# A change to a kernel

A Trainium2 kernel in raw Bass. Each change is traced through the code before it is run; then its result is given, and at the end why.

## The inputs

From the reference program:

~~~python
D_MODEL = 1024
BATCH = 1
SEQ = 256
DEPTH = 1
CHUNK = 64
D_CONV = 512
CONV_WIDTH = 31
N_HEADS = 8
HEAD_DIM = 64
D_ATTN = N_HEADS * HEAD_DIM
D_MIX = D_CONV + D_ATTN
Q_BLOCK = 128
D_FF = 2816
EPS = 1e-6
N_IN = 2 * D_CONV + 3 * D_ATTN + N_HEADS
DEPTH_2 = 2
PLE_DIM = 256
N_A_LAYERS = DEPTH_2 // 2
N_B_LAYERS = DEPTH_2 - N_A_LAYERS
GDN_HEADS = 8
GDN_HEAD_DIM = 128
GDN_WIDTH = GDN_HEADS * GDN_HEAD_DIM
CONV_WIDTH_2 = 4
GDN_CHUNK = 64
SB_HEADS = 8
SB_HEAD_DIM = 128
SB_WIDTH = SB_HEADS * SB_HEAD_DIM
SB_BLOCK = 128
FFN_HIDDEN = -(-8 * D_MODEL // (3 * 256)) * 256
_drawn_inputs = setup_inputs
def setup_inputs(seed=0):
    out = dict(first_inputs(seed))
    for name, value in second_inputs(seed + 1).items():
        if name != "x":
            out[name + "_2"] = value
    return out
def setup_inputs(seed=0):
    import zlib
    import numpy as np
    out = dict(_drawn_inputs(seed))
    spreads = {}
    factors = {'conv_ln_b': 4.036,
     'ffn2_norm': 3.006,
     'ln_mix_2': 3.091,
     'ln_ffn_2': 3.456,
     'ln_ple_2': 8.0,
     'gdn_norm_2': 5.851,
     'kv_norm_2': 5.529,
     'k_norm_2': 8.0,
     'sb_q_norm_2': 8.0}
    for name, (base, spread) in spreads.items():
        noise = np.random.default_rng([zlib.crc32(name.encode()), seed]).standard_normal(out[name].shape)
        drawn = base * np.exp(spread * noise) if base else spread * noise
        out[name] = __import__('jax').numpy.asarray(drawn.astype(out[name].dtype))
    for name, factor in factors.items():
        out[name] = (out[name] * factor).astype(out[name].dtype)
    return out
~~~

## The kernel

This version passes the check below. Parts that the changes do not touch are left out, as marked.

~~~python
from contextlib import ExitStack
import math
import concourse.bass as bass
from concourse import mybir
F32 = mybir.dt.float32
F32R = mybir.dt.float32r
ALU = mybir.AluOpType
ACT = mybir.ActivationFunctionType
AX_X = mybir.AxisListType.X
P = 128
EPS = 1e-6
BIG = 1e30
def build_program(nc, a, out):
    SEQ, D = a["x"].shape[1:]
    NT = SEQ // P
    KD = D // P
    KF = a["ffn1_w2"].shape[1] // P
    NBLK = KF // 2
    DC = a["conv_b"].shape[1]
    CT = DC // P
    TAPS = a["conv_w"].shape[1]
    PAD = TAPS - 1
    H1 = a["forget_b"].shape[1]
    D1 = DC // H1
    H2 = a["gdn_a_log_2"].shape[1]
    HG = H2 // 4
    W4 = a["gdn_conv_2"].shape[1]
    PAD4 = W4 - 1
# ... lines 29 to 35 stand in the diff
    BESIDE = NBLK - 2
    def stream_gate_up(name, w, ple=None):
        first[name] = len(slots)
# ... lines 39 to 78 left out
    wide_slots = {n: (KF if n[:4] == "down" else KD) // 2 for n in WIDE}
    NORM = [a["ffn1_norm"][0], a["mix_norm"][0], a["ffn2_norm"][0], a["final_norm"], a["ln_mix_2"][0],
            a["ln_ffn_2"][0], a["ln_ple_2"][0], a["kv_norm_2"], a["ln_mix_2"][1], a["ln_ffn_2"][1],
# ... lines 82 to 91 stand in the diff
        made = {}
        def sem(name):
            if name not in made:
                made[name] = ctx.enter_context(nc.semaphore(name))
            return made[name]
# ... lines 97 to 102 left out
        def did(name):
            return sem(next(engine for engine, names in ONCE.items() if name in names))
# ... lines 105 to 107 left out
        bank = [ctx.enter_context(nc.psum_tensor(f"bank{i}", [P, 512], F32)) for i in range(8)]
# ... lines 109 to 112 left out
        X = sb("X", [P, NT, D])
        xs = sb("xs", [P, NT, D])
        with ExitStack() as lent:
            core_hi, core_lo = (lent.enter_context(nc.sbuf_tensor(n, [P, KD * SEQ], F32)) for n in ("core_hi", "core_lo"))
        xThi = sb("xThi", [P, KD, SEQ], F32R)
        xTlo = sb("xTlo", [P, KD, SEQ], F32R)
        gain = [sb(f"gain{i}", [P, D]) for i in range(2)]
        ident = sb("ident", [P, P])
        ones = sb("ones", [P, P])
        upto = sb("upto", [P, P])
        sumsq = sb("sumsq", [P, 2 * len(NORM), 2])
        meansq = sb("meansq", [P, 2 * len(NORM)])
        rstd = sb("rstd", [P, 2 * len(NORM)])
# ... lines 126 to 134 stand in the diff
        narrow_m = sb("narrow_m", [P, KD, 2, H1], F32R)
        narrow_g = sb("narrow_g", [P, KD, 2, 2 * H2], F32R)
        fold_m = sb("fold_m", [2 * H1, H1])
        fold_g = sb("fold_g", [4 * H2, 2 * H2])
        a_log = sb("a_log", [P, H2])
# ... lines 140 to 146 stand in the diff
                got += [phase.enter_context(nc.sbuf_tensor(n, s, d)) for n, s, d in always]
                for specs in turns:
                    with ExitStack() as turn:
                        got += [turn.enter_context(nc.sbuf_tensor(n, s, d)) for n, s, d in specs]
# ... lines 151 to 162 stand in the diff
            ("gs", [P, CT, SEQ], F32), ("y", [P, CT, SEQ], F32),
            ("a_nat", [P, NT, DC], F32), ("ln_row", [P, 3, DC], F32),
            ("qz", [P, H1, SEQ], F32), ("kz", [P, H1, SEQ], F32), ("v1", [P, NT, DC], F32),
            ("mask1", [P, P], F32), ("mask_r", [P, P], F32R), ("ident_r", [P, P], F32R), ("diag", [P, CT * PE_TAPS, P], F32),
            ("p2", [P, 2, 384], F32), ("pT1", [P, 2, 384], F32), ("yA", [P, NT, DC], F32),
            ("y_nat", [P, NT, DC], F32), ("flT", [2 * H1, SEQ], F32),
# ... lines 169 to 207 left out
        VN, VNE, R2, TQ = (vn, v0[0]), (vne, v0[1]), (dg, dec), units(flat["u4"], HG)
        o2 = xs
        G_, GL, ROWA, ROWQ, COL, CKS, CQS, CVN, BETA, TMP = range(10)
        raw_in = [sem(f"raw_in{i}") for i in range(RAW)]
        w_hi, w_half, w_lo, w_used = sem("w_hi"), sem("w_half"), sem("w_lo"), sem("w_used")
        def out_bank(t, h):
# ... lines 214 to 225 stand in the diff
                        for i in range(1, ahead(x)))
        def half_split(w):
            return (w_half, HALVED.index(w) + 1) if w in HALVED else (w_lo, split_done(w))
        def piece_in(w, k):
            return sem(f"first_in{PIECES * w + k}")
        def turn(name):
            return TURN.index(name)
        def turned_in(name, t, b=1):
# ... lines 234 to 239 stand in the diff
            return 2 * (n - (n > 8)) + t + 1
        def block_of(f, j):
            return NBLK * f + j
# ... lines 243 to 253 left out
        block = ctx.enter_context(nc.Block())
        @block.sync
# ... lines 256 to 264 stand in the diff
                sp.dma_start(dt_bias[:], a["gdn_dt_bias_2"][0].partition_broadcast(P)).then_inc(done, 16)
                sp.dma_start(head_gain[:, GDNG, :], a["gdn_norm_2"][0].partition_broadcast(P)).then_inc(done, 16)
                sp.dma_start(head_gain[:, KG, :], a["k_norm_2"].partition_broadcast(P)).then_inc(done, 16)
                sp.dma_start(head_gain[:, QG, :], a["sb_q_norm_2"][0].partition_broadcast(P)).then_inc(done, 16)
                sp.dma_start(narrow[:, :, 0:H1], a["w_in"][0].rearrange("(k p) n -> p k n", p=P)[:, :, 5 * 512:])\
                    .then_inc(done, 16)
# ... lines 271 to 285 stand in the diff
                    if w == up_slot(2 + i, 4):
                        if i:
                            sp.wait_ge(sem("p_T"), 1)
                        for t in range(NT):
                            sp.dma_start(p_in[:, t, :], a["p_2"][i, 0, t * P:(t + 1) * P, :]).then_inc(sem("p_in"), 16)
                if w == RAW:
                    load_consts()
                if w == first["mix"] + 8:
                    sp.wait_ge(w_used, first["mix"])
                    for i, name in enumerate(("conv_ln_g", "conv_ln_b", "out_norm_conv")):
                        sp.dma_start(ln_row[:, i, :], a[name][0].partition_broadcast(P)).then_inc(sem("m_rows"), 16)
                if w - RAW in rows_out:
                    n = block_of(*rows_out[w - RAW])
                    sp.wait_ge(sem("ffn_blk"), n + 1)
                    if n >= 2:
                        sp.wait_ge(*read(n - 2))
                    sp.dma_start(hdram[n % 2], hblk[:, n % 2]).then_inc(wrote(n)[0], 16)
                if w - RAW in cols_in:
                    n = block_of(*cols_in[w - RAW])
                    sp.wait_ge(*wrote(n))
                    if n >= 2:
                        sp.wait_ge(sem("ffn_lo"), n - 1)
# ... lines 308 to 310 left out
                if w >= RAW:
                    sp.wait_ge(w_lo, split_done(w - RAW))
                dst = raw[w % RAW]
                for (kind, k), src in pieces:
# ... lines 315 to 318 left out
                    sp.dma_start(view, src).then_inc(piece_in(w, k) if w < FIRST else raw_in[w % RAW], 16)
            for t in range(NT):
                for b in range(2):
                    c = slice(b * 512, (b + 1) * 512)
                    sp.wait_ge(sem("x_ready"), added(len(WIDE) - 1, t, b))
                    sp.dma_start(out[0, t * P:(t + 1) * P, c], X[:, t, c]).then_inc(sem("stored"), 16)
            sp.wait_ge(sem("stored"), 2 * 16 * NT)
        def wait_wide(eng, m, t, b):
# ... lines 327 to 330 left out
            else:
                eng.wait_ge(w_used, first[WIDE[m]] + wide_slots[WIDE[m]])
# ... lines 333 to 335 left out
        def _(act):
# ... lines 337 to 342 left out
            def split(n):
                while split_to[0] < min(n, NSLOT):
                    w = split_to[0]
                    act.wait_ge(raw_in[w % RAW], arrived[w])
                    if w >= SPLIT:
                        act.wait_ge(w_used, w - SPLIT + 1)
                    act.activation(whi[w % SPLIT][:], raw[w % RAW][:], ACT.Copy).then_inc(w_hi, 1)
                    split_to[0] += 1
# ... lines 351 to 365 stand in the diff
                    return
                for b in range(2):
                    c = slice(b * 512, (b + 1) * 512)
                    if b:
                        act.wait_ge(ready, value)
                    ins = act.activation(junk[:, c], X[:, t, c], ACT.Square, scale=1.0 / ROOT_D, accum_out=sumsq[:, 2 * n + t, b:b + 1])
                ins.then_inc(sem("norm_ss"), 1)
            def turn_hi(name, t, dst=None, halves=range(2)):
                dst = dst or xThi
                for b in halves:
                    act.wait_ge(sem("turn_T"), 4 * turn(name) + 2 * t + b + 1)
                    act.activation(dst[:, 4 * b:4 * b + 4, t * P:(t + 1) * P],
                                   bank[4 + b][:].rearrange("p (k c) -> p k c", k=4),
                                   ACT.Copy).then_inc(sem("turn_hi"), 1)
            def norm(n, m, follows, dst=None, before=None):
                if n == 2:
                    split(first[follows] + 2)
                for t in range(NT):
                    if before:
                        before(t)
                    if n == FINAL + 1:
                        norm_sum(n, t, sem("final_g"), t + 1)
                    elif n != 8:
                        norm_sum(n, t, sem("x_ready"), added(m, t))
# ... lines 390 to 394 left out
            def ffn(f):
                def hidden_hi(j):
                    n = block_of(f, j)
                    act.wait_ge(*read(n))
                    act.activation(hidden_tiles(hThi, j), hraw[:, n % 2].rearrange("p b (m q) -> p m b q", m=4),
                                   ACT.Copy).then_inc(sem("ffn_hi"), 1)
                for j in range(NBLK):
# ... lines 402 to 417 left out
                    for t in range(NT):
                        if t == 0:
                            act.wait_ge(sem("ffn_mm0"), NBLK * f + j + 1)
                        else:
                            split(s + 1 + SPLIT)
                            act.wait_ge(w_used, s + 2)
# ... lines 424 to 427 left out
                        act.activation(hnat[:, j % 2, t, :], bank[2 * (j % 2) + t][:, 0:256], ACT.Silu,
                                       scale=1.0 if f else rstd[:, t:t + 1]).then_inc(sem("ffn_silu"), 1)
# ... lines 430 to 432 left out
                    if f == 0 and j == 4:
                        act.wait_ge(sem("consts_in"), 16 * N_LOADS)
                        act.activation(narrow_m[:, :, 0, :], narrow[:, :, 0:H1], ACT.Copy)
                        act.activation(narrow_g[:, :, 0, :], narrow[:, :, H1:], ACT.Copy).then_inc(did("narrow_hi"), 1)
# ... lines 437 to 440 left out
            def mixer1():
                s = first["mix"]
                split(s + 1 + SPLIT)
                act.wait_ge(w_used, s + 2)
                for t in range(NT):
                    ins = act.activation(a_nat[:, t, :], bank[t][:], ACT.Copy)
                ins.then_inc(did("m_a"), 1)
                act.wait_ge(*once("m_flx"))
                act.activation(flT[:], bank[6][0:2 * H1, 0:SEQ], ACT.Copy).then_inc(did("m_flT"), 1)
                def diagonals(taps):
# ... lines 451 to 457 stand in the diff
                diagonals(range(PE_TAPS // 2)).then_inc(did("m_diag0"), 1)
                split(s + 3 + SPLIT)
                act.wait_ge(w_used, s + 4)
# ... lines 461 to 478 left out
                act.activation(cumx[:, :, :, D1], z6[:, :, :, 0], ACT.Copy).then_inc(did("m_cum_in"), 1)
# ... lines 480 to 482 left out
                diagonals(range(PE_TAPS // 2, PE_TAPS)).then_inc(did("m_diag1"), 1)
# ... lines 484 to 552 left out
            def mixer2():
# ... lines 554 to 630 left out
                for q in range(UNITS):
                    t, g = q // HG, q % HG
                    act.wait_ge(sem("g_vn"), q + 1)
                    for h in range(4):
                        ins = act.activation(bv[:, t, (4 * g + h) * P:(4 * g + h + 1) * P], bank[4 + q][:, h * P:(h + 1) * P], ACT.Copy,
                                             scale=vec[:, BETA, t, 4 * g + h:4 * g + h + 1])
# ... lines 637 to 672 left out
                        act.activation(gate_s[:, t, h * 512:(h + 1) * 512], out_bank(t, h)[:], ACT.Sigmoid).then_inc(sem("gate_s"), 1)
                return gate
            def mixer3(gate):
# ... lines 676 to 728 left out
                act.wait_ge(w_used, s + 8)
# ... lines 730 to 734 left out
                act.wait_ge(w_used, s + 10)
# ... lines 736 to 741 left out
                act.wait_ge(w_used, s + 12)
# ... lines 743 to 754 left out
                turn_hi("sb", 0, halves=(1,))
                split(last_group("sb_out") + SPLIT)
                turn_hi("sb", 1)
            def piece_hi(w, k):
# ... lines 759 to 782 stand in the diff
            mixer1()
            norm(2, 1, "up1")
            ffn(1)
            split(last_group("down1") + SPLIT)
            norm(4, 2, "gdn", before=lambda t: norm_sum(FINAL, t, sem("x_ready"), added(2, t)))
# ... lines 788 to 915 left out
        def _(dve):
# ... lines 917 to 922 left out
            def split(n):
                while split_to[0] < min(n, NSLOT):
                    w = split_to[0]
                    dve.wait_ge(w_hi, split_done(w))
                    if w in HALVED:
                        c = slice(0, SLOT // 2)
                        dve.tensor_tensor(wlo[w % SPLIT][:, c], raw[w % RAW][:, c], whi[w % SPLIT][:, c].bitcast(F32),
                                          ALU.subtract).then_inc(w_half, 1)
                    c = slice(SLOT // 2 if w in HALVED else 0, SLOT)
                    dve.tensor_tensor(wlo[w % SPLIT][:, c], raw[w % RAW][:, c], whi[w % SPLIT][:, c].bitcast(F32),
                                      ALU.subtract).then_inc(w_lo, 1)
                    split_to[0] += 1
            def norm_scale(n, t):
                if n == 8:
                    dve.wait_ge(sem("turn_T"), 4 * turn("n7") + 2 * t + 2)
# ... lines 938 to 944 stand in the diff
                    part = slice(b * 512, (b + 1) * 512)
                    dve.scalar_tensor_tensor(out=xs[:, t, part], in0=X[:, t, part], scalar=rstd[:, c:c + 1], in1=gain[n % 2][:, part],
                                             op0=ALU.mult, op1=ALU.mult).then_inc(sem("turn_in"), 1)
            def turn_lo(name, t, hi=None, lo=None):
                hi, lo = hi or xThi, lo or xTlo
                for b in range(2):
                    dve.wait_ge(sem("turn_hi"), 4 * turn(name) + 2 * t + b + 1)
                    part = (slice(None), slice(4 * b, 4 * b + 4), slice(t * P, (t + 1) * P))
                    dve.tensor_tensor(lo[part], bank[4 + b][:].rearrange("p (k c) -> p k c", k=4),
                                      hi[part].bitcast(F32), ALU.subtract).then_inc(sem("turn_lo"), 1)
# ... lines 955 to 966 left out
            def residual(name, scale):
                m = WIDE.index(name)
                def add(t):
                    for h in range(2):
                        wait_wide(dve, m, t, h)
                        dve.scalar_tensor_tensor(
                            out=X[:, t, h * 512:(h + 1) * 512], in0=out_bank(t, h)[:], scalar=scale,
                            in1=X[:, t, h * 512:(h + 1) * 512], op0=ALU.mult, op1=ALU.add).then_inc(sem("x_ready"), 1)
                split(last_group(name) + SPLIT)
                return add
            def ffn(f):
# ... lines 978 to 982 left out
                def hidden_blocks(j):
# ... lines 984 to 987 left out
                    dve.transpose(hblk[:, n % 2].rearrange("p i (m q) -> p m i q", m=4),
                                  hnat[:, j % 2].rearrange("p t (k i q) -> p (t k) i q", k=2, i=4)).then_inc(sem("ffn_blk"), 1)
                for j in range(NBLK):
                    s = up_slot(f, j)
                    if f >= 2 and j == BESIDE - 2:
                        dve.wait_ge(sem("p_hi"), f - 1)
                        dve.tensor_tensor(pTlo[:].rearrange("p k t -> p (k t)"), bank[6][:],
                                          pThi[:].rearrange("p k t -> p (k t)").bitcast(F32), ALU.subtract).then_inc(sem("p_lo"), 1)
# ... lines 996 to 999 left out
                    for t in range(NT):
# ... lines 1001 to 1004 left out
                        if f:
                            dve.tensor_tensor(h, h, up, ALU.mult).then_inc(sem("ffn_h"), 1)
                        else:
                            dve.scalar_tensor_tensor(out=h, in0=up, scalar=rstd[:, t:t + 1], in1=h,
                                                     op0=ALU.mult, op1=ALU.mult).then_inc(sem("ffn_h"), 1)
# ... lines 1010 to 1016 left out
                hidden_lo(NBLK - 2)
                split(first[f"down{f}"] + SPLIT + 4)
# ... lines 1019 to 1027 stand in the diff
                   .then_inc(did("narrow_lo"), 1)
            def mixer1():
                s = first["mix"]
                taps = [0]
                def convolve(n):
                    for k in range(taps[0], min(taps[0] + n, TAPS - PE_TAPS)):
# ... lines 1034 to 1043 stand in the diff
                split(s + 3 + SPLIT)
                dve.wait_ge(*once("m_sig"))
                dve.wait_ge(*once("m_zero_u"))
# ... lines 1047 to 1113 left out
            def mixer2():
# ... lines 1115 to 1142 left out
                def paired(q):
                    dve.wait_ge(sem("g_AQ"), q + 1)
                    dve.tensor_tensor(U[q], A_[q], pair[:].unsqueeze(1).broadcast_to([P, 4, P]), ALU.mult).then_inc(sem("i_pair"), 1)
                def unit_diagonal(q):
                    dve.wait_ge(sem("i_pair"), q + 1)
                    dve.tensor_tensor(U[q], U[q], ident[:].unsqueeze(1).broadcast_to([P, 4, P]), ALU.add).then_inc(sem("i_one"), 1)
                def first_T(q):
# ... lines 1150 to 1158 left out
                for b in range(6):
                    split(s + 2 * b + 1 + SPLIT)
                    if b == 5:
# ... lines 1162 to 1168 left out
                        step(dve.tensor_tensor(vec[:, COL], lk, vec[:, G_], ALU.subtract))
                        dve.tensor_tensor(vec[:, CVN], vec[:, COL], vec[:, GL], ALU.add)
                        dve.tensor_tensor(vec[:, ROWA], vec[:, TMP], lk, ALU.add).then_inc(did("g_vec"), 1)
                    dve.wait_ge(sem("g_u"), b + 1)
                    if b:
# ... lines 1174 to 1180 stand in the diff
                                dve.wait_ge(sem("g_conv"), 4 * (W4 * b + k - 1) + c + 1)
                                ins = dve.scalar_tensor_tensor(out=y4[:, c, :], in0=src, scalar=w, in1=y4[:, c, :],
                                                               op0=ALU.mult, op1=ALU.add)
# ... lines 1184 to 1195 left out
                dve.wait_ge(w_used, s + 14)
# ... lines 1197 to 1206 left out
                for l in range(1, 6):
                    b, n = 2 ** l, UNITS * (l - 1)
                    for q in range(UNITS):
                        dve.wait_ge(sem("i_Y"), n + q + 1)
                        dve.tensor_tensor(Y[q].rearrange("p (h i j) -> p h i j", h=4, j=b),
                                          bank[q][:].rearrange("p (h i j) -> p h i j", h=4, j=2 * b)[:, :, :, 0:b],
                                          lvl[:, l - 1, :].rearrange("p (i j) -> p i j", j=b).unsqueeze(1).broadcast_to([P, 4, 64 // b, b]),
                                          ALU.mult).then_inc(sem("i_Y_in"), 1)
# ... lines 1215 to 1256 left out
                            ins.then_inc(sem("turn_in"), 1)
# ... lines 1258 to 1280 left out
                        dve.wait_ge(sem("gate_s"), 4 * i + 2 * t + b + 1)
# ... lines 1282 to 1292 left out
                        dve.wait_ge(sem("turn_T"), 4 * turn("n8") + 4)
# ... lines 1294 to 1298 left out
            def mixer3(add):
# ... lines 1300 to 1305 left out
                def softplus(heads):
                    for h in heads:
# ... lines 1308 to 1310 left out
                        dve.tensor_tensor(sab[:, h, :], sab[:, h, :], smask[:], ALU.mult).then_inc(sem("sb_sp"), 1)
# ... lines 1312 to 1314 left out
                dve.scalar_tensor_tensor(out=head_gain[:, QG, :], in0=head_gain[:, QG, :], scalar=P ** -0.5, in1=head_gain[:, KG, :],
                                         op0=ALU.mult, op1=ALU.mult).then_inc(did("s_qg"), 1)
# ... lines 1317 to 1338 left out
                turn_lo("sb", 0)
                split(s + 12 + SPLIT)
                turn_lo("sb", 1)
            def piece_lo(w, k):
# ... lines 1343 to 1374 stand in the diff
            mixer1()
            add = residual("mix_out", 1.0)
            norm(2, "up1", before=add)
            ffn(1)
            add = residual("down1", 0.5)
            def final_norm(t):
# ... lines 1381 to 1387 stand in the diff
                c = 2 * FINAL + t
                dve.tensor_scalar(X[:, t, :], xs[:, t, :], rstd[:, c:c + 1], None, ALU.mult).then_inc(sem("final_x"), 1)
            norm(4, "gdn", before=final_norm)
# ... lines 1391 to 1403 left out
        def _(pe):
# ... lines 1405 to 1413 left out
            def rows(w, t, src, k0, nk, psums, begins, ends, only=None, by_bank=None, between=None):
# ... lines 1415 to 1417 left out
                for n, (k, c) in enumerate(order):
# ... lines 1419 to 1422 left out
                    at = (k * len(psums) + c) * 512
# ... lines 1424 to 1428 left out
            def turn_T(name, t, halves=range(2)):
# ... lines 1430 to 1433 left out
                        pe.wait_ge(sem("turn_lo"), before)
# ... lines 1435 to 1437 left out
                    ins.then_inc(sem("turn_T"), 1)
            def turned(name, t, b=1):
                pe.wait_ge(sem("turn_lo"), 4 * turn(name) + 2 * t + b + 1)
# ... lines 1441 to 1488 left out
            def block_cols(s, src, banks, k_ready=None, halfway=None):
                tiles = [slice(0, SEQ)] if k_ready is None else [slice(t * P, (t + 1) * P) for t in range(NT)]
                for t, tok in enumerate(tiles):
                    for h in range(2):
# ... lines 1493 to 1498 left out
                        for k in range(4):
                            for c in range(4):
                                at = k * 512 + c * P
# ... lines 1502 to 1519 left out
            def tile_ready(name, turn_too=True):
                def ready(t, b):
                    if t and b == 0 and turn_too:
                        turn_T(name, t)
                    turned(name, t, b)
                return ready
            def ffn(f):
                def first_blocks():
                    s, name = up_slot(f, 0), turn_of_up[f]
                    def part(i, t):
# ... lines 1530 to 1537 left out
                        if t:
                            ins.then_inc(w_used, 1)
                        elif i % 2:
                            ins.then_inc(sem("ffn_mm0"), 1)
# ... lines 1542 to 1549 left out
                for j in range(2 if f else 0, NBLK):
# ... lines 1551 to 1553 left out
                        if (h, t) == (0, 1):
                            ple_product(f - 2, 1)
                    if f == 0 and j == 0:
# ... lines 1557 to 1563 stand in the diff
                        p_turn(f - 2)
                    if f == 0 and j == 2:
                        setup()
                def ready(i):
                    if i == 0:
                        if f == 0:
                            pe.wait_ge(*once("m_tap"))
                        pe.wait_ge(sem("ffn_h"), 2 * (NBLK * f + NBLK - 2) + 2)
                    pe.wait_ge(sem("ffn_lo"), NBLK * f + i + 1)
# ... lines 1573 to 1585 stand in the diff
                block_rows(s, xT, [bank[0], bank[1]], k_ready=tile_ready("n1", False), tilewise=True,
                           inside=lambda: turn_T("n1", 1))
                pe.wait_ge(sem("x_ready"), added(0, 1))
# ... lines 1589 to 1599 left out
                folded(bank[6], SEQ, flT, fold_m, H1).then_inc(did("m_fl"), 1)
# ... lines 1601 to 1626 left out
                def conv_tap(n):
                    k, t = n // NT, n % NT
                    at = TAPS - PE_TAPS + k + t * P
# ... lines 1630 to 1700 left out
                block_rows(s, xT, [bank[0], bank[1]], k_ready=tile_ready("n4"), tilewise=True)
# ... lines 1702 to 1819 left out
                pe.wait_ge(sem("p_in"), 32 * (i + 1))
# ... lines 1821 to 1833 left out
            def mixer3():
# ... lines 1835 to 1840 left out
                            pe.wait_ge(sem("turn_lo"), 4 * turn("n8") + 4)
# ... lines 1842 to 1868 left out
                def part(i, t):
# ... lines 1870 to 1914 left out
                def ready(i, t):
                    if (i, t) == (0, 0):
                        pe.wait_ge(sem("sb_o_in"), 3)
                    if (i, t) == (1, 0):
                        turn_T("sb", 0, (1,))
                    if (i, t) == (2, 0):
                        turn_T("sb", 1)
                    if i % 2 == 0:
                        turned("sb", t, i // 2)
# ... lines 1924 to 1960 stand in the diff
            mixer2()
            wide("gdn_out", xT, None, next_turn("n5"), ready_t=one_tile_first("gdn"))
            wide("down2", hT, ffn(2), next_turn("n6"))
            wide("ple_g0", xT, None, next_turn("n7"), ready_t=one_tile_first("n6"))
            wide("sb_out", xT, None, next_turn("n9"), ready_t=mixer3())
# ... lines 1966 to 1987 left out
~~~

## The check

Each version is built for the chip and then run in the instruction-level simulator with its race detector on. The run must end, and the outputs must be finite and agree with the reference within bounds. A version can fail by a data race, a semaphore race, a deadlock, NaN or inf, wrong values, a read of memory that it has not written, or a refusal by the build. The simulator fills memory that was never written with NaN and refuses most reads of bytes that still belong to an earlier tile.

## Change 1, to the kernel above

~~~diff
--- before.py
+++ after.py
@@ -29,7 +29,7 @@
     QKV = 3 * H2
     PLE = a["p_2"].shape[3]
     RAW, SPLIT = 4, 4
-    WARM = 11
+    WARM = 14
     PE_TAPS = 6
     SLOT = 4 * 512
     slots, first = [], {}
@@ -82,10 +82,10 @@
             a["ln_ple_2"][1]]
     FINAL = 3
     ROOT_D = math.isqrt(D)
-    gain_before = {"up0": [0], "mix": [1], "up1": [2], "gdn": [3, 4], "up2": [5], "ple_p0": [6],
+    gain_before = {"mix": [1], "up1": [2], "gdn": [3, 4], "up2": [5], "ple_p0": [6],
                    "kv": [7, 8], "up3": [9], "ple_p1": [10]}
-    TURN = ["n0", "n1", "n2", "n4", "gdn", "n5", "n6", "n7", "n8", "sb", "n9", "n10"]
-    turn_of_up = ["n0", "n2", "n5", "n9"]
+    TURN = ["n1", "n2", "n4", "gdn", "n5", "n6", "n7", "n8", "sb", "n9", "n10"]
+    turn_of_up = [None, "n2", "n5", "n9"]
     with ExitStack() as ctx:
         def sb(name, shape, dt=F32):
             return ctx.enter_context(nc.sbuf_tensor(name, shape, dt))
@@ -126,9 +126,9 @@
         final_sq = sb("final_sq", [P, NT])
         eps_col = sb("eps_col", [P, 1])
         half = sb("half", [P, 16])
-        chan = sb("chan", [P, CT])
-        tap = sb("tap", [P, CT, TAPS])
-        tap4 = sb("tap4", [P, QKV, W4])
+        tap = sb("tap", [P, TAPS + 1, CT])
+        chan = tap[:, TAPS]
+        tap4 = sb("tap4", [P, W4, QKV])
         attn_gain = sb("attn_gain", [P, DC])
         forget_b = sb("forget_b", [P, H1])
         narrow = sb("narrow", [P, KD, 24])
@@ -140,7 +140,8 @@
         dt_bias = sb("dt_bias", [P, H2])
         head_gain = sb("head_gain", [P, 3, P])
         GDNG, KG, QG = range(3)
-        sb("level", [P, 40])
+        gain_col = sb("gain_col", [P, KD])
+        sb("level", [P, 32])
         def region(always, *turns):
             got = []
             with ExitStack() as phase:
@@ -151,12 +152,12 @@
             return got
         with ExitStack() as lent:
             gate_s = lent.enter_context(nc.sbuf_tensor("gate_s", [P, NT, D], F32))
-        hThi, hTlo, hnat, hblk, hraw, p_in, pThi, pTlo, pp, row_chan, row_tap, row_tap4 = region(
+        hThi, hTlo, hnat, hblk, hraw, p_in, pThi, pTlo, pp, row_tap, row_tap4, row_gain = region(
             [("hThi", [P, NBLK, 4, P], F32R), ("hTlo", [P, NBLK, 4, P], F32R),
              ("hnat", [P, 2, NT, 256], F32), ("hblk", [P, 2, 4, P], F32), ("hraw", [P, 2, 4, P], F32)],
             [("p_in", [P, NT, PLE], F32), ("pThi", [P, 2, SEQ], F32R), ("pTlo", [P, 2, SEQ], F32R),
              ("pp", [P, NT, D], F32)],
-            [("row_chan", [CT, P], F32), ("row_tap", [TAPS, DC], F32), ("row_tap4", [W4, QKV * P], F32)])
+            [("row_tap", [P, P], F32), ("row_tap4", [W4 * QKV, P], F32), ("row_gain", [KD, P], F32)])
         hdram = [nc.dram_tensor(f"hidden{i}", [P, 4, P], F32, kind="Internal").ap() for i in range(2)]
         (gs, y, a_nat, ln_row, qz, kz, v1, mask1, mask_r, ident_r, diag, p2, pT1, yA, y_nat, flT, u, cumx, zf, zfe, lf,
          nmx, rsum, rinv, yst, yms, yrs, c_sums, c_nmean, c_ssq, c_var, c_rstd) = region([
@@ -214,12 +215,12 @@
             return bank[(6, 7, 2, 3)[2 * t + h]]
         arrived, total = [], [0] * RAW
         for w, pieces in enumerate(slots):
-            if w >= 2:
+            if w >= 3:
                 total[w % RAW] += 16 * len(pieces)
             arrived.append(total[w % RAW])
         def ahead(follows):
             return {"up1": 3, "up2": 3, "up3": 3, "ple_g0": 4, "kv": 4, "ple_g1": 4}.get(follows, 2)
-        FIRST, PIECES = 2, 4
+        FIRST, PIECES = 3, 4
         def split_done(w, piece=PIECES - 1):
             return PIECES * w + piece + 1 if w < FIRST else w + 1 + FIRST * (PIECES - 1)
         HALVED = sorted(first[x] + i for x in ("mix", "up1", "gdn", "up2", "ple_g0", "kv", "up3", "ple_g1")
@@ -234,6 +235,8 @@
             return 4 * [x for x in TURN if x != "sb"].index(name) + 2 * t + b + 1
         def added(m, t, b=1):
             return 4 * m + 2 * t + b + 1
+        def gain_done(n):
+            return sem(f"gain_in{n % 2}"), 16 * (n // 2 + n % 2)
         def nth(n, t):
             if n in (FINAL, FINAL + 1):
                 return 2 * FINAL + 2 * t + n - FINAL + 1
@@ -256,9 +259,9 @@
         def _(sp):
             def load_consts():
                 done = sem("consts_in")
-                sp.dma_start(row_chan[:], a["conv_b"][0].rearrange("(c p) -> c p", p=P)).then_inc(done, 16)
-                sp.dma_start(row_tap[:], a["conv_w"][0]).then_inc(done, 16)
-                sp.dma_start(row_tap4[:], a["gdn_conv_2"][0]).then_inc(done, 16)
+                sp.dma_start(row_tap[TAPS * CT:, :], a["conv_b"][0].rearrange("(c p) -> c p", p=P)).then_inc(done, 16)
+                sp.dma_start(row_tap[0:TAPS * CT, :], a["conv_w"][0].rearrange("k (c p) -> (k c) p", p=P)).then_inc(done, 16)
+                sp.dma_start(row_tap4[:], a["gdn_conv_2"][0].rearrange("k (c p) -> (k c) p", p=P)).then_inc(done, 16)
                 sp.dma_start(attn_gain[:], a["out_norm_attn"][0].partition_broadcast(P)).then_inc(done, 16)
                 sp.dma_start(forget_b[:], a["forget_b"][0].partition_broadcast(P)).then_inc(done, 16)
                 sp.dma_start(a_log[:], a["gdn_a_log_2"][0].partition_broadcast(P)).then_inc(done, 16)
@@ -271,15 +274,18 @@
                 sp.dma_start(narrow[:, :, H1:H1 + 2 * H2],
                              a["gdn_w_in_2"][0].rearrange("(k p) n -> p k n", p=P)[:, :, 8 * 512:]).then_inc(done, 16)
             for w, pieces in enumerate(slots):
-                if w < NT:
-                    sp.dma_start(X[:, w, :], a["x"][0, w * P:(w + 1) * P, :]).then_inc(sem(f"x_in{w}"), 16)
+                if w == 0:
+                    for t in range(NT):
+                        sp.dma_start(X[:, t, :], a["x"][0, t * P:(t + 1) * P, :]).then_inc(sem(f"x_in{t}"), 16)
+                        if t == 0:
+                            sp.dma_start(row_gain[:], NORM[0].rearrange("(k p) -> k p", p=P)).then_inc(sem("first_gain"), 16)
                 for name, s0 in first.items():
                     if s0 != w:
                         continue
                     for n in gain_before.get(name, []):
                         if n - 2 == FINAL:
                             sp.wait_ge(sem("final_x"), NT)
-                        elif n >= 2:
+                        elif n > 2:
                             sp.wait_ge(sem("turn_in"), turned_in(f"n{n - 2}", 1))
                         sp.dma_start(gain[n % 2][:], NORM[n].partition_broadcast(P)).then_inc(sem(f"gain_in{n % 2}"), 16)
                 for i in range(2):
@@ -351,15 +357,14 @@
             def norm_sum(n, t, ready, value):
                 whole = n in (0, FINAL + 1)
                 act.wait_ge(ready, value - (not whole))
-                i = turn(f"n{max(n, 4) if n == FINAL else n}")
-                if i and n not in (FINAL, FINAL + 1):
-                    act.wait_ge(sem("turn_T"), 4 * (i - 1) + 2 * t + 2)
+                if n > 1 and n not in (FINAL, FINAL + 1):
+                    act.wait_ge(sem("turn_T"), 4 * (turn(f"n{n}") - 1) + 2 * t + 2)
                 if n == FINAL + 1:
                     act.wait_ge(sem("norm_ss"), nth(FINAL, t))
                 if n == FINAL and t:
                     act.wait_ge(sem("norm_ss"), nth(FINAL + 1, t - 1))
                 spare = hnat[:].rearrange("p a b c -> p (a b c)")
-                junk = gate_s[:, t, :] if n == 0 else spare if n in (FINAL, FINAL + 1) else xs[:, t, :]
+                junk = spare if n in (FINAL, FINAL + 1) else xs[:, t, :]
                 if whole:
                     act.activation(junk, (xs if n == FINAL + 1 else X)[:, t, :], ACT.Square,
                                    accum_out=sumsq[:, 2 * n + t, 0:1]).then_inc(sem("norm_ss"), 1)
@@ -451,7 +456,7 @@
                     for k in taps:
                         for c in range(CT):
                             ins = act.activation(diag[:, CT * k + c, :], ident[:], ACT.Copy,
-                                                 scale=tap[:, c, TAPS - PE_TAPS + k:TAPS - PE_TAPS + k + 1])
+                                                 scale=tap[:, TAPS - PE_TAPS + k, c:c + 1])
                     return ins
                 split(s + 2 + SPLIT)
                 act.wait_ge(*once("m_tap"))
@@ -759,24 +764,22 @@
                 c = slice(k * 512, (k + 1) * 512)
                 act.wait_ge(piece_in(w, k), 16)
                 act.activation(whi[w][:, c], raw[w][:, c], ACT.Copy).then_inc(w_hi, 1)
-            def first_hi(t, b):
-                act.wait_ge(sem("turn_T"), 2 * t + b + 1)
-                act.activation(xThi[:, 4 * b:4 * b + 4, t * P:(t + 1) * P], bank[4 + b][:].rearrange("p (k c) -> p k c", k=4),
-                               ACT.Copy).then_inc(sem("turn_hi"), 1)
-            first_hi(0, 0)
-            first_hi(0, 1)
-            piece_hi(0, 0)
-            piece_hi(0, 1)
-            piece_hi(0, 2)
-            piece_hi(0, 3)
-            piece_hi(1, 0)
-            piece_hi(1, 1)
-            norm_sum(0, 0, sem("x_in0"), 16)
-            piece_hi(1, 2)
-            piece_hi(1, 3)
-            first_hi(1, 0)
-            first_hi(1, 1)
-            norm_sum(0, 1, sem("x_in1"), 16)
+            def first_hi(k):
+                act.wait_ge(sem("first_T"), k + 1)
+                if k == 0:
+                    act.wait_ge(sem("first_col"), 1)
+                act.activation(xThi[:, k, :], bank[4 + k // 2][:, (k % 2) * SEQ:(k % 2 + 1) * SEQ], ACT.Copy,
+                               scale=gain_col[:, k:k + 1]).then_inc(sem("first_hi"), 1)
+            first_hi(0)
+            first_hi(1)
+            for k in range(2, KD):
+                piece_hi((k - 2) // PIECES, (k - 2) % PIECES)
+                first_hi(k)
+            for n in range(KD - 2, FIRST * PIECES):
+                piece_hi(n // PIECES, n % PIECES)
+                if n == 2 * PIECES - 1:
+                    norm_sum(0, 0, sem("x_in0"), 16)
+                    norm_sum(0, 1, sem("x_in1"), 16)
             ffn(0)
             split(last_group("down0") + SPLIT)
             norm(1, 0, "mix")
@@ -938,7 +941,7 @@
                 else:
                     dve.wait_ge(sem("norm_rstd"), nth(n, t))
                 c = 2 * (7 if n == 8 else n) + t
-                dve.wait_ge(sem(f"gain_in{n % 2}"), 16 * (n // 2 + 1))
+                dve.wait_ge(*gain_done(n))
                 if n == FINAL + 1:
                     dve.wait_ge(sem("final_x"), t + 1)
                 for b in range(2):
@@ -1019,9 +1022,8 @@
                 hidden_lo(NBLK - 1)
             def setup():
                 dve.wait_ge(*once("setup_T"))
-                dve.tensor_copy(chan[:], bank[7][:, 0:CT])
-                dve.tensor_copy(tap[:].rearrange("p c k -> p (c k)"), bank[7][:, 16:16 + CT * TAPS])
-                dve.tensor_copy(tap4[:].rearrange("p c k -> p (c k)"), bank[7][:, 160:160 + QKV * W4]).then_inc(did("m_tap"), 1)
+                dve.tensor_copy(tap[:].rearrange("p k c -> p (k c)"), bank[7][:, 0:P])
+                dve.tensor_copy(tap4[:].rearrange("p k c -> p (k c)"), bank[7][:, P:P + W4 * QKV]).then_inc(did("m_tap"), 1)
                 dve.wait_ge(*once("narrow_hi"))
                 dve.tensor_tensor(narrow_m[:, :, 1, :], narrow[:, :, 0:H1], narrow_m[:, :, 0, :].bitcast(F32), ALU.subtract)
                 dve.tensor_tensor(narrow_g[:, :, 1, :], narrow[:, :, H1:], narrow_g[:, :, 0, :].bitcast(F32), ALU.subtract)\
@@ -1034,10 +1036,10 @@
                         for c in range(CT):
                             src = u[:, c, k:k + SEQ]
                             if k == 0:
-                                ins = dve.tensor_scalar(y[:, c, :], src, tap[:, c, k:k + 1], chan[:, c:c + 1], ALU.mult, ALU.add)
+                                ins = dve.tensor_scalar(y[:, c, :], src, tap[:, k, c:c + 1], chan[:, c:c + 1], ALU.mult, ALU.add)
                             else:
                                 dve.wait_ge(sem("c_conv"), CT * (k - 1) + c + 1)
-                                ins = dve.scalar_tensor_tensor(out=y[:, c, :], in0=src, scalar=tap[:, c, k:k + 1],
+                                ins = dve.scalar_tensor_tensor(out=y[:, c, :], in0=src, scalar=tap[:, k, c:c + 1],
                                                                in1=y[:, c, :], op0=ALU.mult, op1=ALU.add)
                             ins.then_inc(sem("c_conv"), 1)
                     taps[0] = min(taps[0] + n, TAPS - PE_TAPS)
@@ -1174,7 +1176,7 @@
                         dve.wait_ge(*y4_free(b))
                     for k in range(W4):
                         for c in range(4):
-                            w, src = tap4[:, 4 * b + c, k:k + 1], u4[:, c, k:k + SEQ]
+                            w, src = tap4[:, k, 4 * b + c:4 * b + c + 1], u4[:, c, k:k + SEQ]
                             if k == 0:
                                 ins = dve.tensor_scalar(y4[:, c, :], src, w, None, ALU.mult)
                             else:
@@ -1343,32 +1345,21 @@
                 c = slice(k * 512, (k + 1) * 512)
                 dve.wait_ge(w_hi, split_done(w, k))
                 dve.tensor_tensor(wlo[w][:, c], raw[w][:, c], whi[w][:, c].bitcast(F32), ALU.subtract).then_inc(w_lo, 1)
-            def first_scale(t, b):
-                c = slice(b * 512, (b + 1) * 512)
-                dve.wait_ge(sem(f"x_in{t}"), 16)
-                dve.wait_ge(sem("gain_in0"), 16)
-                dve.tensor_tensor(xs[:, t, c], X[:, t, c], gain[0][:, c], ALU.mult).then_inc(sem("turn_in"), 1)
-            def first_lo(t, b):
-                part = (slice(None), slice(4 * b, 4 * b + 4), slice(t * P, (t + 1) * P))
-                dve.wait_ge(sem("turn_hi"), 2 * t + b + 1)
-                dve.tensor_tensor(xTlo[part], bank[4 + b][:].rearrange("p (k c) -> p k c", k=4), xThi[part].bitcast(F32),
-                                  ALU.subtract).then_inc(sem("turn_lo"), 1)
-            first_scale(0, 0)
-            first_scale(0, 1)
-            first_lo(0, 0)
-            first_lo(0, 1)
-            piece_lo(0, 0)
-            piece_lo(0, 1)
-            piece_lo(0, 2)
-            piece_lo(0, 3)
-            first_scale(1, 0)
-            piece_lo(1, 0)
-            first_scale(1, 1)
-            piece_lo(1, 1)
-            piece_lo(1, 2)
-            piece_lo(1, 3)
-            first_lo(1, 0)
-            first_lo(1, 1)
+            def first_lo(k):
+                dve.wait_ge(sem("first_hi"), k + 1)
+                dve.scalar_tensor_tensor(out=xTlo[:, k, :], in0=bank[4 + k // 2][:, (k % 2) * SEQ:(k % 2 + 1) * SEQ],
+                                         scalar=gain_col[:, k:k + 1], in1=xThi[:, k, :].bitcast(F32),
+                                         op0=ALU.mult, op1=ALU.subtract).then_inc(sem("first_lo"), 1)
+            dve.wait_ge(sem("first_gain_T"), 1)
+            dve.tensor_copy(gain_col[:], bank[3][:, 0:KD]).then_inc(sem("first_col"), 1)
+            dve.wait_ge(sem("first_col"), 1)
+            first_lo(0)
+            first_lo(1)
+            for k in range(2, KD):
+                piece_lo((k - 2) // PIECES, (k - 2) % PIECES)
+                first_lo(k)
+            for n in range(KD - 2, FIRST * PIECES):
+                piece_lo(n // PIECES, n % PIECES)
             ffn(0)
             add = residual("down0", 0.5)
             norm(1, "mix", before=add)
@@ -1381,7 +1372,7 @@
                 add(t)
                 dve.wait_ge(sem("x_ready"), added(2, t))
                 dve.wait_ge(sem("turn_T"), 4 * (turn("n4") - 1) + 2 * t + 2)
-                dve.wait_ge(sem(f"gain_in{FINAL % 2}"), 16 * (FINAL // 2 + 1))
+                dve.wait_ge(*gain_done(FINAL))
                 dve.tensor_tensor(xs[:, t, :], X[:, t, :], gain[FINAL % 2][:], ALU.mult).then_inc(sem("final_g"), 1)
                 dve.wait_ge(sem("final_g"), t + 1)
                 dve.wait_ge(sem("norm_rstd"), nth(FINAL, t))
@@ -1557,7 +1548,7 @@
                         first_block()
                         continue
                     block_rows(up_slot(f, j), xT, [bank[2 * (j % 2) + t] for t in range(NT)],
-                               k_ready=tile_ready("n0") if j == 0 else None, tilewise=j == 0, done0="ffn_mm0",
+                               done0="ffn_mm0",
                                beside=second_product if f >= 2 and j == BESIDE else None,
                                free=(lambda t: pe.wait_ge(sem("ffn_h"), 2 * (NBLK * f + j - 2) + t + 1)) if j >= 2 else None)
                     if f >= 2 and j == BESIDE - 3:
@@ -1573,13 +1564,8 @@
                 return ready
             def setup():
                 pe.wait_ge(sem("consts_in"), 16 * N_LOADS)
-                pe.transpose(bank[7][:, 0:CT], row_chan[:], ident[0:CT, 0:CT])
-                for c in range(CT):
-                    pe.transpose(bank[7][:, 16 + c * TAPS:16 + (c + 1) * TAPS], row_tap[:, c * P:(c + 1) * P],
-                                 ident[0:TAPS, 0:TAPS])
-                for c in range(QKV):
-                    ins = pe.transpose(bank[7][:, 160 + c * W4:160 + (c + 1) * W4], row_tap4[:, c * P:(c + 1) * P],
-                                       ident[0:W4, 0:W4])
+                pe.transpose(bank[7][:, 0:P], row_tap[:], ident[:])
+                ins = pe.transpose(bank[7][:, P:P + W4 * QKV], row_tap4[:], ident[0:W4 * QKV, 0:W4 * QKV])
                 ins.then_inc(did("setup_T"), 1)
             def mixer1():
                 s = first["mix"]
@@ -1924,37 +1910,32 @@
                 return ready
             def next_turn(name):
                 return lambda: turn_T(name, 0)
-            def first_turn(t, b):
-                pe.wait_ge(sem("turn_in"), turned_in("n0", t, b))
-                if t:
-                    pe.wait_ge(sem("turn_lo"), b + 1)
-                for k in range(4):
-                    ins = pe.transpose(bank[4 + b][:, k * P:(k + 1) * P], xs[:, t, (4 * b + k) * P:(4 * b + k + 1) * P], ident[:])
-                ins.then_inc(sem("turn_T"), 1)
+            def first_turn():
+                pe.wait_ge(sem("first_gain"), 16)
+                pe.transpose(bank[3][:, 0:KD], row_gain[:], ident[0:KD, 0:KD]).then_inc(sem("first_gain_T"), 1)
+                for t in range(NT):
+                    pe.wait_ge(sem(f"x_in{t}"), 16)
+                    for k in range(KD):
+                        at = (k % 2) * SEQ + t * P
+                        ins = pe.transpose(bank[4 + k // 2][:, at:at + P], X[:, t, k * P:(k + 1) * P], ident[:])
+                        if t:
+                            ins.then_inc(sem("first_T"), 1)
             def first_block():
-                for t in range(NT):
-                    for h in range(2):
-                        pe.wait_ge(sem("turn_lo"), 2 * t + h + 1)
-                        for k in range(4):
-                            if t == 0:
-                                pe.wait_ge(w_lo, split_done(h, k))
-                            if (t, h, k) == (0, 1, 3):
-                                first_turn(1, 0)
-                                first_turn(1, 1)
+                for h in range(2):
+                    for k in range(4):
+                        pe.wait_ge(sem("first_lo"), 4 * h + k + 1)
+                        pe.wait_ge(w_lo, split_done(h, k))
+                        for t in range(NT):
                             at = slice(k * 512, (k + 1) * 512)
                             ins = passes(bank[t][:], [x[:, 4 * h + k, t * P:(t + 1) * P] for x in xT], [x[:, at] for x in ring(h)],
                                          h == 0 and k == 0, h == 1 and k == 3)
-                        if t:
-                            ins.then_inc(w_used, 1)
-                        elif h:
-                            ins.then_inc(sem("ffn_mm0"), 1)
+                            if h == 1 and k == 3 and t == 0:
+                                ins.then_inc(sem("ffn_mm0"), 1)
+                    ins.then_inc(w_used, 1)
             pe.wait_ge(*once("consts"))
             for i in range(WARM):
-                pe.matmul(bank[7][:, 0:P], ones[:], ident[:], start=True, stop=True)
-            first_turn(0, 0)
-            first_turn(0, 1)
-            for i in range(3):
-                pe.matmul(bank[7][:, 0:P], ones[:], ident[:], start=True, stop=True)
+                pe.matmul(bank[2][:, 0:P], ones[:], ident[:], start=True, stop=True)
+            first_turn()
             wide("down0", hT, ffn(0), next_turn("n1"))
             wide("mix_out", xT, None, next_turn("n2"), MIX_PAIRS, MIX_ORDER, ready_t=mixer1())
             wide("down1", hT, ffn(1), next_turn("n4"))
~~~

### Trace

1. The diff, in order.
   - WARM goes 11 to 14. "up0" leaves `gain_before`. "n0" leaves `TURN`.
   - `tap` becomes [P, TAPS+1, CT] with `chan` as its last row, and `tap4` becomes [P, W4, QKV]. `gain_col` is added and `level` shrinks.
   - `row_tap`, `row_tap4` and `row_gain` replace the old constant rows.
   - Slot counting and FIRST go 2 to 3. `gain_done` is added.
   - SP loads both x tiles and `row_gain` at w == 0.
   - `norm_sum` gets a new wait guard and a new junk buffer.
   - ACT and DVE openings are rewritten per k: `first_hi(k)`, `first_lo(k)`, banks 4 to 7, bank 3.
   - Readers of `tap` and `tap4` are reindexed.
   - PE `setup`, `first_turn` and `first_block` are rewritten, and the warm matmuls move to bank 2.

2. Space. `chan` (4) plus `tap` (124) was 128 floats, and the new `tap` is 32·4 = 128. `level` 40 equals `gain_col` 8 plus 32. The constant-row turn shrinks from 512 + 2048 + 12288 bytes to 3·512. No growth.

3. Do the constants land where they are read? `row_tap[0:124]` holds row k·4+c and `row_tap[124:128]` holds the bias. One transpose gives `bank[7][:, 0:128]`, with column k·4+c, and is copied to `tap` "p k c". Hence `tap[:, 31]` is `chan`. For `tap4`, row k·24+c has 96 rows, landing in columns 128 to 223, and is read as `tap4[:, k, 4*b+c]`. The identities are 128 and 96 square, which match. Load count: three DMAs replaced three, so `16 * N_LOADS` still fits. This holds.

4. Gain semaphores. `gain[0]` now gets n = 2, 4, 6, 8, 10, and `gain_done(2)` = 16·(1+0) = 16, with n = 10 giving 80. For odd n, n = 1 gives 16, n = 3 gives 32 and n = 9 gives 80. Each matches its load number. n = 2 now has no wait, and nothing earlier uses `gain[0]`. For n = 3, `turned_in("n1", 1)` = 0 + 2 + 1 + 1 = 4, which is what the four n1 scale increments produce now that `first_scale` is gone. Counts agree.

5. Does `xs` as junk for norm 0 hurt? ACT writes `xs[:, t, :]`. The new `first_turn` reads X, not `xs`, so there is no concurrent reader. `norm_scale(1)` writes `xs` after `norm_rstd`, which lies behind the later norm_ss. Dropping the `turn_T` wait for n = 1 is consistent, since no transpose of `xs` precedes it.

6. FIRST = 3. ACT does pieces 0 to 5 inside k = 2..7, then n = 6..11. DVE does the same. `split_done(0,0)` = 1, `split_done(1,3)` = 8 and `split_done(2,3)` = 12, and slot 3 gives 3+1+9 = 13. The order on both queues matches. Slot 2 uses `piece_in(2,k)`, and `arrived` starts at w >= 3. The initial `split_to` and the piece layout of slot 2 stand in lines left out, so nothing is concluded from them.

7. Do the opening waits close a cycle? PE waits `first_gain`, transposes into bank 3 and increments `first_gain_T`. DVE copies to `gain_col` and increments `first_col`. ACT waits `first_T` ≥ 1 and `first_col` ≥ 1, and DVE `first_lo(0)` waits `first_hi` ≥ 1. PE then waits `first_lo` ≥ 1 and `w_lo` ≥ 1, which needs DVE past `first_lo(0..1)` and `first_hi(0..1)`, neither of which needs the block. No cycle. `w_used` gets 2 and `ffn_mm0` 1, as before.

8. Values. `first_hi` gives the rounded bank·gain, and `first_lo` gives bank·gain minus hi. `rstd` is still applied in `ffn(0)`. The two groups in `first_block` go to banks 0 and 1, so their starts do not clear each other. Bank 3 is rewritten by block j = 1, behind `first_lo` and therefore behind the copy.

9. Who else touches banks 4 to 7 while `first_hi` reads? The writer:
   `ins = pe.transpose(bank[4 + k // 2][:, at:at + P], X[:, t, k * P:(k + 1) * P], ident[:])`, with `if t: ins.then_inc(sem("first_T"), 1)`.
   For t = 0, k = 0..7 fills columns 0:128 and 256:384 of banks 4 to 7. For t = 1:
   - k = 0 writes bank 4 columns 128:256 and raises `first_T` to 1.
   - k = 1 writes bank 4 columns 384:512 and raises it to 2.

   The reader `first_hi(0)` waits `first_T` ≥ 1 and reads `bank[4][:, 0:256]`. Bytes: columns 0:256 against 384:512, disjoint.

10. Is the bank, not the byte, ordered? Between the PE transpose of k = 1, t = 1 and ACT `first_hi(0)`, the ACT wait covers only k = 0, and PE has no wait between k = 0 and k = 1. All 128 partitions are involved, so the same bank and the same four quadrants are open to both engines at once. The Trainium skill, on its PSUM page, says that two engines on one bank and quadrant collide even at disjoint columns, and that PSUM must be guarded by bank. Middle trip: `first_hi(2)` waits for `first_T` ≥ 3 while k = 3 writes bank 5. Last pair: `first_hi(6)` waits for 7 while k = 7 writes bank 7. Later pairs are probably separated in time by `piece_hi`, but nothing orders them.

11. Does `first_col` separate the first pair? The bank 3 transpose precedes the `x_in0` wait on PE, and `first_col` follows it through DVE. It may be up long before t = 1 begins, so it does not hold ACT until k = 1 is finished.

12. A second pair: `first_lo(0)` on DVE reads bank 4 columns 0:256 after `first_hi` ≥ 1, while ACT goes straight to `first_hi(1)`, reading bank 4 columns 256:512. Nothing orders these two. The same PSUM page counts ScalarE reads against VectorE reads as collisions. The old opening filled a whole bank before `turn_T` rose, and ACT then DVE took that bank in turn. That discipline is lost here.

13. Weighing. Constants, gain counts, splits and the wait chain hold on the printed lines. The unordered bank 4 accesses come in the first microseconds, and the PE write of k = 1 directly follows the increment that releases ACT. A byte-only detector would let this through. With bank conflicts counted as races, the forecast is a data race on bank 4 between the PE transpose and `first_hi(0)`.

Verdict before the run: it fails with a data race (chance of passing: 33 in 100).

### Result

The version failed with a data race.

~~~text
PsumBankConflict: PSUM bank conflict (core 0): Activation READ(bank4) and the earlier PE WRITE(bank4) both use PSUM bank 4, partitions 0-31, and nothing orders them: the earlier instruction is PE instruction #25 and engine Activation is only synchronized with PE instructions through #24.
Prior Instruction I-4944 :  PE Matmult out=[dt.float32@bank4_set+384:[[512, 128], [1, 128]]] in=[dt.float32@ident_set:[[128, 128], [1, 128]], dt.float32@X_set+1152:[[2048, 128], [1, 128]]] start_tensor_calc=True stop_tensor_calc=True is_transpose=True tile_size=(128, 128) tile_position=(0, 0)  update:S[first_T]++1
Current Instruction I-1143 : ACT Activation wait:S[first_col]>=1 out=[dt.float32r@xThi_set:[[2048, 128], [1, 256]]] in=[dt.float32@bank4_set:[[512, 128], [1, 256]], 0, dt.float32@gain_col_set:[[8, 128], [1, 1]], 0] func=ActivationFunctionType.Copy  update:S[first_hi]++1
~~~

## Trying a fix

Step 10 found this fault: I-4944, PE #25, is its k = 1, t = 1 transpose (column 384, `X` offset 1152); I-1143 is `first_hi(0)`, covered only through #24. A repair must order whole banks, including step 12's pair, `first_lo(0)` beside `first_hi(1)`, so both waits need the bank's second count.

~~~diff
--- before.py
+++ after.py
@@ -766,5 +766,5 @@
                 act.activation(whi[w][:, c], raw[w][:, c], ACT.Copy).then_inc(w_hi, 1)
             def first_hi(k):
-                act.wait_ge(sem("first_T"), k + 1)
+                act.wait_ge(sem("first_T"), 2 * (k // 2) + 2)
                 if k == 0:
                     act.wait_ge(sem("first_col"), 1)
@@ -1347,5 +1347,5 @@
                 dve.tensor_tensor(wlo[w][:, c], raw[w][:, c], whi[w][:, c].bitcast(F32), ALU.subtract).then_inc(w_lo, 1)
             def first_lo(k):
-                dve.wait_ge(sem("first_hi"), k + 1)
+                dve.wait_ge(sem("first_hi"), 2 * (k // 2) + 2)
                 dve.scalar_tensor_tensor(out=xTlo[:, k, :], in0=bank[4 + k // 2][:, (k % 2) * SEQ:(k % 2 + 1) * SEQ],
                                          scalar=gain_col[:, k:k + 1], in1=xThi[:, k, :].bitcast(F32),
~~~

The waits become 2, 4, 6 and 8, so PE finishes each of banks 4 to 7 before ACT reads it, and ACT finishes before DVE reads it. ACT's opening waits on no `first_lo` or `w_lo`, and PE's eight transposes wait on neither, so no cycle appears. Counts and space stay unchanged. The remaining risk is a hidden fault in left-out lines, such as the initial `split_to` or the `before` count in `turn_T`. Chance of passing: 80 in 100.

The patched version passed the check.

The passing run confirms that both waits together satisfy the check; neither was tested alone, and the patched version was not run on a chip. The patch cures the conflict and gives up the hand-off per k inside a bank from PE to ACT and from ACT to DVE. It keeps the rest of the new opening, with `first_lo` still counted per k for PE. "PE's eight transposes" is short: `first_turn` issues 16 of `X` and one of `row_gain`; eight raise `first_T`. The forecast's remaining risk was a guess at left-out lines.

## Why change 1 failed

The deciding rule comes from the Trainium skill's PSUM page and from the message: two engines must not use one bank and quadrant unordered, whichever columns they touch. Before the change, `first_turn(t, b)` raised `turn_T` once, after the fourth transpose into its bank, and the `turn_hi` wait put DVE behind ACT's read of that bank.

A chip would be harmed when the accesses overlap: the page measures `PSUM_COLLISION`, with wrong data for colliding reads. Whether these two overlap in time on a chip is not run.

The trace in hindsight. Step 10 decided the outcome, by setting the wait of `first_hi(0)` against the k = 1 transpose in the same bank. Step 11's doubt about `first_col` is settled too: the message shows that wait present on the ACT instruction and the conflict raised all the same.

Step 12's second fault, `first_lo(0)` on DVE against `first_hi(1)` on ACT in bank 4, is real in the code but not named by the message. The patched version lacks it, since `first_lo(0)` there waits for `first_hi` ≥ 2.

Step 6 left the `split_to` start and the pieces of slot 2 to lines not printed; the passing run showed no fault there. The spacing by `piece_hi` in step 10 and the timing in step 13 were estimates, not run.

To carry over. When a change packs two results into one PSUM bank and signals each separately, check that any two accesses by different engines to the same bank and quadrant are ordered one way or the other, reads against reads included. Here that took a wait on ACT that covers PE's last write to the bank, and a wait on DVE that covers both of ACT's reads of it.
